# A change to a kernel

A Trainium2 kernel in Tile for eight cores. Each change is traced through the code before it is run; then its result is given, and at the end why.

## The inputs

From the reference program:

~~~python
D_MODEL = 1024
BATCH = 1
SEQ = 512
DEPTH = 2
D_MIX = D_MODEL
HEAD_DIM = 64
H_FOX = 6
FOX_W = H_FOX * HEAD_DIM
CONV_GROUPS = 4
CONV_W = CONV_GROUPS * HEAD_DIM
CONV_K = 3
H_MLA = 6
Q_LORA = 256
KV_LORA = 256
QK_NOPE = 64
QK_ROPE = 32
V_DIM = 64
MLA_W = H_MLA * V_DIM
N_OUT_HEADS = D_MIX // HEAD_DIM
IN_W = 3 * FOX_W + H_FOX + 3 * CONV_W + Q_LORA + KV_LORA + QK_ROPE
ROPE_THETA = 10000.0
Q_BLOCK = 128
D_FF = 2816
N_EXPERTS = 8
TOP_K = 2
D_EXPERT = 3584
MOE_BLOCK = 128
N_DENSE = (DEPTH + 1) // 2
N_MOE = DEPTH // 2
ALPHA = (2 * DEPTH) ** 0.25
BETA = (8 * DEPTH) ** -0.25
LN_EPS = 1e-5
RMS_EPS = 1e-6
kernel_name = 'hybrid_fox_conv_mla_deepnorm_moe'
_drawn_inputs = setup_float32
def setup_float32(seed: int = 0) -> dict:
    key = jax.random.key(0)
    ks = jax.random.split(key, 24)
    def nrm(k, shape, scale):
        return jax.random.normal(k, shape, jnp.float32) * scale
    return {
        'x': nrm(ks[0], (BATCH, SEQ, D_MODEL), 1.0),
        'c': nrm(ks[1], (BATCH, D_MODEL), 1.0),
        'w_mod': nrm(ks[2], (DEPTH, D_MODEL, 6 * D_MODEL), 0.3 * D_MODEL ** -0.5),
        'b_mod': nrm(ks[3], (DEPTH, 6 * D_MODEL), 0.02),
        'w_in': nrm(ks[4], (DEPTH, D_MODEL, IN_W), D_MODEL ** -0.5),
        'b_fgate': jnp.linspace(1.0, 5.0, H_FOX, dtype=jnp.float32)[None, :] + nrm(ks[5], (DEPTH, H_FOX), 0.1),
        'w_conv': nrm(ks[6], (DEPTH, CONV_K, CONV_W), CONV_K ** -0.5),
        'q_norm_g': 1.0 + nrm(ks[7], (DEPTH, Q_LORA), 0.02),
        'kv_norm_g': 1.0 + nrm(ks[8], (DEPTH, KV_LORA), 0.02),
        'w_uq': nrm(ks[9], (DEPTH, Q_LORA, H_MLA * (QK_NOPE + QK_ROPE)), Q_LORA ** -0.5),
        'w_ukv': nrm(ks[10], (DEPTH, KV_LORA, H_MLA * (QK_NOPE + V_DIM)), KV_LORA ** -0.5),
        'head_norm_g': 1.0 + nrm(ks[11], (DEPTH, D_MIX), 0.02),
        'w_o': nrm(ks[12], (DEPTH, D_MIX, D_MODEL), BETA * D_MIX ** -0.5),
        'ln1_g': 1.0 + nrm(ks[13], (DEPTH, D_MODEL), 0.02),
        'ln1_b': nrm(ks[14], (DEPTH, D_MODEL), 0.02),
        'ln2_g': 1.0 + nrm(ks[15], (DEPTH, D_MODEL), 0.02),
        'ln2_b': nrm(ks[16], (DEPTH, D_MODEL), 0.02),
        'ffn_w_gate': nrm(ks[17], (N_DENSE, D_MODEL, D_FF), D_MODEL ** -0.5),
        'ffn_w_up': nrm(ks[18], (N_DENSE, D_MODEL, D_FF), D_MODEL ** -0.5),
        'ffn_w_down': nrm(ks[19], (N_DENSE, D_FF, D_MODEL), BETA * D_FF ** -0.5),
        'router_w': nrm(ks[20], (N_MOE, D_MODEL, N_EXPERTS), D_MODEL ** -0.5),
        'exp_w_gate': nrm(ks[21], (N_MOE, N_EXPERTS, D_MODEL, D_EXPERT), D_MODEL ** -0.5),
        'exp_w_up': nrm(ks[22], (N_MOE, N_EXPERTS, D_MODEL, D_EXPERT), D_MODEL ** -0.5),
        'exp_w_down': nrm(ks[23], (N_MOE, N_EXPERTS, D_EXPERT, D_MODEL), BETA * D_EXPERT ** -0.5),
    }
def setup_float32(seed=0):
    import zlib
    import numpy as np
    out = dict(_drawn_inputs(seed))
    spreads = {}
    factors = {'q_norm_g': 8.0, 'kv_norm_g': 5.372, 'head_norm_g': 4.138}
    for name, (base, spread) in spreads.items():
        noise = np.random.default_rng([zlib.crc32(name.encode()), seed]).standard_normal(out[name].shape)
        drawn = base * np.exp(spread * noise) if base else spread * noise
        out[name] = jnp.asarray(drawn.astype(out[name].dtype))
    for name, factor in factors.items():
        out[name] = (out[name] * factor).astype(out[name].dtype)
    return out
def setup_inputs():
    return {k: jnp.asarray(v).astype(jnp.bfloat16) for k, v in setup_float32(0).items()}
~~~

## The kernel

This version passes the check below. Parts that the changes do not touch are left out, as marked.

~~~python
# ... lines 1 to 9 stand in the diff
ALPHA = 4.0 ** 0.25
GROUPS = [list(range(8))]
CORES = ("core_a", "core_b", "hbm")
def input_shard_spec():
    return {
        "x": (None, CORES, None),
        "w_mod": (None, None, CORES),
        "ffn_w_gate": (None, None, CORES),
        "ffn_w_up": (None, None, CORES),
        "ffn_w_down": (None, CORES, None),
        "exp_w_gate": (None, None, None, CORES),
        "exp_w_up": (None, None, None, CORES),
# ... lines 22 to 28 stand in the diff
    for p in range(3):
        for a in range(2):
            for j in range(3):
                base[32 * j + 2 * p + a, 256 + p * 128 + a * 64:256 + p * 128 + (a + 1) * 64] = 1.0
    mask = np.zeros((8, 128, 512), np.float32)
    for r in range(8):
        q = r * 64 + np.arange(64)
        m = np.where(np.arange(512)[None, :] <= q[:, None], 0.0, -1e30)
        mask[r, 0:64] = m
        mask[r, 64:128] = m
    inv = 10000.0 ** (-np.arange(0, 32, 2, dtype=np.float32) / np.float32(32))
    ang = np.arange(512, dtype=np.float32)[None, :] * inv[:, None].astype(np.float32)
    cos, sin = np.cos(ang), np.sin(ang)
    rope = np.zeros((8, 32, 2, 64), np.float32)
    for r in range(8):
        s = slice(r * 64, r * 64 + 64)
        rope[r, 0:16, 0] = cos[:, s]
# ... lines 46 to 82 stand in the diff
        for n, cnt in (("ln1_g", 16), ("ln1_b", 16), ("ln2_g", 16), ("ln2_b", 16), ("head_norm_g", 16),
                       ("q_norm_g", 4), ("kv_norm_g", 4)):
            nc.sync.dma_start(out=vecB[o:o + cnt, :], in_=ins[n].rearrange("l (k p) -> (l k) p", p=128))
            VB[n] = o
            o += cnt
        nc.sync.dma_start(out=vecB[o:o + 12, :], in_=ins["w_conv"].rearrange("l j (t p) -> (l j t) p", p=128))
# ... lines 89 to 98 stand in the diff
            w = {}
            w["in"] = wp.tile([128, 8, 2470], BF16, name="w_in", tag="w_in")
            src = ins["w_in"][l].rearrange("(k p) n -> p k n", p=128)
            for k in range(8):
                nc.sync.dma_start(out=w["in"][:, k, :], in_=src[:, k, :])
            w["uq"] = wp.tile([128, 2, 576], BF16, name="w_uq")
            nc.sync.dma_start(out=w["uq"][:], in_=ins["w_uq"][l].rearrange("(k p) n -> p k n", p=128))
            w["ukv"] = wp.tile([128, 2, 768], BF16, name="w_ukv")
            nc.sync.dma_start(out=w["ukv"][:], in_=ins["w_ukv"][l].rearrange("(k p) n -> p k n", p=128))
            w["o"] = wp.tile([128, 8, 1024], BF16, name="w_o", tag="w_o")
# ... lines 109 to 122 stand in the diff
        V.tensor_copy(idb[:], base[:, 0:128])
        blk = cp.tile([128, 128], BF16, name="blk")
# ... lines 125 to 130 stand in the diff
        V.memset(onesb[:], 1.0 / 1024)
        ones256 = cp.tile([128, 128], BF16, name="ones256")
        V.memset(ones256[:], 1.0 / 256)
        eps_ln = cp.tile([128, 1], F32, name="eps_ln")
        V.memset(eps_ln[:], 1e-5)
        eps_rms = cp.tile([128, 1], F32, name="eps_rms")
        V.memset(eps_rms[:], 1e-6)
        bfg32 = cp.tile([6, 2], F32, name="bfg32")
        V.tensor_copy(bfg32[:], bfg[:])
        pA = ps([128, 104], BF16)
        nc.tensor.transpose(pA[:], vecA[:], idb[0:104, 0:104])
        vA = cp.tile([128, 104], F32, name="vA")
        V.tensor_copy(vA[:], pA[:])
        pB = ps([128, 100], BF16)
# ... lines 145 to 152 left out
        xT = sp2.tile([128, 8, 64], F32, name="xT")
# ... lines 154 to 163 left out
        for l in range(2):
# ... lines 165 to 172 left out
            with tc.collective(replica_groups=GROUPS, shared_outs=[every[:]], sems=1) as cc:
                inc = cc.remote_dma_broadcast_einops(every[:], mine[:], remote_sem=cc.sems[0], repeat="R p f -> S p R f")
                cc.wait_inc(cc.sems[0], inc, acquire=[every[:]])
# ... lines 176 to 180 left out
        def chunk(l, c):
            return mods[l][:, c * 8:(c + 1) * 8]
        def bc(v, n=64):
            return v.unsqueeze(2).to_broadcast([v.shape[0], v.shape[1], n])
        def combine(g, b, scale, shift, name):
            A = cp.tile([128, 8], F32, name=name + "A")
            B = cp.tile([128, 8], F32, name=name + "B")
            V.tensor_tensor(A[:], g, scale, op=ALU.mult)
            V.tensor_tensor(B[:], b, scale, op=ALU.mult)
            V.tensor_tensor(B[:], B[:], shift, op=ALU.add)
            return A[:], B[:]
        def affine(n, A, B):
            h32 = sp.tile([128, 8, 64], F32, name="h32")
            V.tensor_tensor(h32[:], n, bc(A), op=ALU.mult)
            V.tensor_tensor(h32[:], h32[:], bc(B), op=ALU.add)
            hi = sp2.tile([128, 8, 64], F16, name="h_hi")
# ... lines 197 to 203 stand in the diff
            for k in range(8):
                mm(pm[:], lhsT=ones32[:], rhs=r[:, k, :], start=(k == 0), stop=(k == 7))
            mean = sp.tile([128, 64], F32, name="ln_mean")
            V.tensor_copy(mean[:], pm[:])
            V.tensor_tensor(r[:], r[:], mean[:].unsqueeze(1).to_broadcast([128, 8, 64]), op=ALU.subtract)
            sq = sp.tile([128, 8, 64], BF16, name="ln_sq")
            S.activation(sq[:], r[:], ACT.Square)
            pv = ps([128, 64])
            for k in range(8):
                mm(pv[:], lhsT=onesb[:], rhs=sq[:, k, :], start=(k == 0), stop=(k == 7))
            rstd = sp.tile([128, 64], F32, name="ln_rstd")
            S.activation(rstd[:], pv[:], ACT.Ln, bias=eps_ln[:])
            S.activation(rstd[:], rstd[:], ACT.Exp, scale=-0.5)
            V.tensor_tensor(r[:], r[:], rstd[:].unsqueeze(1).to_broadcast([128, 8, 64]), op=ALU.mult)
            return r
        def residual(n, g, b):
            x = sp2.tile([128, 8, 64], F32, name="xT")
# ... lines 221 to 223 left out
        def mixer(l, w, h32, hhi):
# ... lines 225 to 313 left out
            for src in (lhi, llo):
                for k in range(2):
                    mm(pVM[:], lhsT=src[:, 2 + k, :], rhs=ukv[:, k, :, 64:128], start=(i == 0), stop=(i == 3))
                    i += 1
            km = sp.tile([96, 6, 64], F16, name="km")
            V.tensor_copy(km[0:64], pKM[:])
            S.copy(vs[:, 384:768], pVM[:].rearrange("p h d -> p (h d)"))
            kr1 = sp.tile([96, 64], F32, name="kr1")
            kr2 = sp.tile([96, 64], F32, name="kr2")
            V.tensor_tensor(kr1[64:96], pR[64:96, :], rope[64:96, 0, :], op=ALU.mult)
            V.tensor_tensor(kr2[64:96], pR[96:128, :], rope[64:96, 1, :], op=ALU.mult)
            V.tensor_tensor(km[64:96], kr1[64:96].unsqueeze(1).to_broadcast([32, 6, 64]),
                            kr2[64:96].unsqueeze(1).to_broadcast([32, 6, 64]), op=ALU.add)
# ... lines 327 to 333 stand in the diff
                rs = cc.sems[0]
                for dst, src in ((lfa[:], lf[:]), (hla[:], halo[:]),
                                 (kfa[:].rearrange("p r a f -> p r (a f)"), kf[:].rearrange("p a f -> p (a f)")),
                                 (kma[:].rearrange("p r a f -> p r (a f)"), km[:].rearrange("p a f -> p (a f)")),
                                 (vsa[:], vs[:])):
                    tot += cc.remote_dma_broadcast_einops(dst, src, remote_sem=rs, repeat="R p f -> S p R f")
                cc.wait_inc(rs, tot, acquire=[kfa[:], kma[:], vsa[:], lfa[:], hla[:]])
            pQ = ps([128, 3, 64])
            for t in range(3):
                proj(pQ[:, t, :], t * 128, 128)
            qf = sp.tile([128, 3, 64], F16, name="qf")
            S.copy(qf[:], pQ[:])
            pQM = ps([128, 6, 64])
            for h in range(6):
                i = 0
                for src in (lhi, llo):
                    for k in range(2):
                        mm(pQM[:, h, :], lhsT=wq[:, k, h, :], rhs=src[:, k, :], start=(i == 0), stop=(i == 3))
                        i += 1
            qm = sp.tile([96, 6, 64], F16, name="qm")
            S.copy(qm[0:64], pQM[0:64])
            qr1 = sp.tile([96, 6, 64], F32, name="qr1")
            qr2 = sp.tile([96, 6, 64], F32, name="qr2")
            V.tensor_tensor(qr1[64:96], pQM[64:96], rope[64:96, 0, :].unsqueeze(1).to_broadcast([32, 6, 64]), op=ALU.mult)
# ... lines 358 to 368 stand in the diff
            V.tensor_tensor_scan(out=Fc[:], data0=mixer.ones6[:], data1=lfa[:].rearrange("p r f -> p (r f)"), initial=0.0,
                                 op0=ALU.mult, op1=ALU.add)
            G = sp.tile([6, 512], F32, name="G", tag="G")
            V.tensor_scalar(G[:], Fc[:], -8.0, None, op0=ALU.mult)
            V.tensor_copy(fst[0:6, :], G[:])
            V.tensor_tensor(G[:], G[:], fst[0:6, :], op=ALU.subtract)
            V.tensor_copy(fst[32:38, :], G[:])
            gm = sp.tile([6, 512], BF16, name="gm")
            V.tensor_copy(gm[:], G[:])
            V.tensor_tensor(fst[64:70, :], G[:], gm[:], op=ALU.subtract)
            oT = sp.tile([128, 8, 64], F32, name="oT")
            pOs = []
            for grp in range(2):
                pO = ps([128, 6, 64])
                pOs.append(pO)
                for p in range(3):
                    pS_ = ps([128, 8, 64])
                    for a in range(2):
                        o_ = pS_[a * 64:(a + 1) * 64]
                        if grp == 0:
                            mm(o_, lhsT=qf[a * 64:(a + 1) * 64, p, :], rhs=kfa[a * 64:(a + 1) * 64, :, p, :],
                               start=True, stop=False, skip_group_check=True)
                        else:
                            mm(o_, lhsT=qm[:, 2 * p + a, :], rhs=kma[:, :, 2 * p + a, :], start=True, stop=True)
# ... lines 393 to 399 stand in the diff
                    V.tensor_scalar(mx[:], mx[:], -sc, None, op0=ALU.mult)
                    pr = sp2.tile([128, 512], F16, name="pr")
                    S.activation(pr[:], sm[:], ACT.Exp, bias=mx[:], scale=sc)
                    pT = ps([64, 8, 128], F16)
                    for r in range(8):
                        nc.tensor.transpose(pT[:, r, :], pr[:, r * 64:(r + 1) * 64], id16[:])
                    pt = sp2.tile([64, 8, 128], F16, name="pt")
                    V.tensor_copy(pt[:], pT[:])
                    for a in range(2):
                        h = 2 * p + a
                        hv = grp * 384 + h * 64
                        for r in range(8):
                            mm(pO[0:64, h, :], lhsT=vsa[:, r, hv:hv + 64], rhs=pt[:, r, a * 64:(a + 1) * 64],
# ... lines 413 to 418 left out
                for a in range(2):
                    t0 = 0 if grp == 0 else 5
                    V.tensor_tensor(oT[a * 64:(a + 1) * 64, t0:t0 + 3, :],
                                    pO[0:64].rearrange("p (t a) f -> p a t f", a=2)[:, a],
                                    rd[:].rearrange("p (t a) f -> p a t f", a=2)[:, a], op=ALU.mult)
            V.tensor_copy(hz[:, 1:9, :], hla[:])
            V.tensor_copy(u[:, :, 0:2], hz[:, bass.ds(pid, 1), :].rearrange("p o (t j) -> p (o t) j", t=2))
            cw = vec("w_conv", l, 6)
            for t in range(2):
                cv = sp2.tile([128, 64], F32, name="cv")
                V.tensor_scalar(cv[:], u[:, t, 0:64], cw[:, t:t + 1], None, op0=ALU.mult)
                V.scalar_tensor_tensor(out=cv[:], in0=u[:, t, 1:65], scalar=cw[:, 2 + t:3 + t], in1=cv[:], op0=ALU.mult, op1=ALU.add)
                V.scalar_tensor_tensor(out=cv[:], in0=u[:, t, 2:66], scalar=cw[:, 4 + t:5 + t], in1=cv[:], op0=ALU.mult, op1=ALU.add)
                V.tensor_tensor(oT[:, 3 + t, :], cv[:], bg[:, t, :], op=ALU.mult)
            osq = sp.tile([128, 8, 64], BF16, name="osq")
# ... lines 434 to 440 stand in the diff
            on = sp.tile([128, 8, 64], F16, name="on")
            V.tensor_tensor(on[:], oT[:], ors[:], op=ALU.mult)
            pY = ps([128, 8, 64])
            for m in range(8):
                for t in range(8):
                    mm(pY[:, m, :], lhsT=w["o"][:, t, m * 128:(m + 1) * 128], rhs=on[:, t, :], start=(t == 0), stop=(t == 7))
            return pY
        hz = cp.tile([128, 9, 4], F32, name="hz")
        V.memset(hz[:], 0.0)
# ... lines 450 to 456 stand in the diff
            with tc.collective(replica_groups=GROUPS, shared_outs=outs_, sems=1) as cc:
                tot = cc.remote_dma_broadcast_einops(ha[:].rearrange("p r k f -> p r (k f)"), hhi[:].rearrange("p k f -> p (k f)"),
                                                     remote_sem=cc.sems[0], repeat="R p f -> S p R f")
                if extra is not None:
                    tot += cc.remote_dma_broadcast_einops(extra[0][:].rearrange("p r k f -> p r (k f)"),
                                                          extra[1][:].rearrange("p k f -> p (k f)"),
                                                          remote_sem=cc.sems[0], repeat="R p f -> S p R f")
                cc.wait_inc(cc.sems[0], tot, acquire=outs_)
            return ha
        def reduce_scatter(send):
            recv = ap.tile([128, 8, 512], F16, name="recv", tag="vsa")
            with tc.collective(replica_groups=GROUPS, shared_outs=[recv[:]], sems=1) as cc:
                inc = cc.remote_dma_broadcast_einops(recv[:], send[:], remote_sem=cc.sems[0], rearrange="R p S f -> S p R f")
                cc.wait_inc(cc.sems[0], inc, acquire=[recv[:]])
            pY = ps([128, 8, 64])
# ... lines 472 to 491 stand in the diff
        pY = mixer(0, W0, h32, hhi)
        n = layer_norm(pY[:], 0, chunk(0, 2), xT)
        A, B = combine(vec("ln1_g", 0, 8), vec("ln1_b", 0, 8), chunk(0, 4), chunk(0, 3), "c0")
# ... lines 495 to 509 stand in the diff
        A, B = combine(vec("ln2_g", 0, 8), vec("ln2_b", 0, 8), chunk(1, 1), chunk(1, 0), "c1")
        h32, hhi = affine(n[:], A, B)
        xT = residual(n, vec("ln2_g", 0, 8), vec("ln2_b", 0, 8))
        pY = mixer(1, W1, h32, hhi)
        n = layer_norm(pY[:], 1, chunk(1, 2), xT)
# ... lines 515 to 587 stand in the diff
        nc.sync.dma_start(out=outs[0][0].rearrange("(r p) d -> p r d", p=64), in_=xa[:])
~~~

## The check

Each version is built for the chip and then run in the instruction-level simulator with its race detector on. The run must end, and the outputs must be finite and agree with the reference within bounds. A version can fail by a data race, a semaphore race, a deadlock, NaN or inf, wrong values, a read of memory that it has not written, or a refusal by the build. The simulator fills memory that was never written with NaN and refuses most reads of bytes that still belong to an earlier tile. Tile gives a tile its slot at its first write; tiles of one tag take their slots in the order in which the code first writes them, while other ready work may be reordered; a deadlock over slots is found when the kernel is built. The race detector takes semaphore waits and drains, with what follows from them, as order. Queue order serves between TensorE's matmuls and transposes, except in the row-tile case below; on another engine it does not order a compute instruction's write after an earlier compute instruction's read, whatever the distance. It also counts as data races, when nothing orders them, two engines on one PSUM bank and 32-partition quadrant, reads included; two matmuls from different row tiles of one tiling mode into one bank and quadrant; and two Pool instructions in which different Q7 cores both read or both write the same 16 partitions, the cores being counted from each operand's start partition. A wait on an engine's compute instruction covers its earlier compute instructions. Most reads of SBUF or PSUM bytes last written under another tensor's name are refused, padding included.

## Change 1, to the kernel above

~~~diff
--- before.py
+++ after.py
@@ -1,9 +1,12 @@
 import numpy as np
 from concourse import mybir
+from concourse.dve_ops import TENSOR_MUL_SAT
 import concourse.bass as bass
 F32 = mybir.dt.float32
 F16 = mybir.dt.float16
 BF16 = mybir.dt.bfloat16
+I32 = mybir.dt.int32
+U32 = mybir.dt.uint32
 ACT = mybir.ActivationFunctionType
 ALU = mybir.AluOpType
 AX = mybir.AxisListType
@@ -22,7 +25,11 @@
         "exp_w_down": (None, None, CORES, None),
     }
 def _tables():
-    base = np.zeros((128, 640), np.float32)
+    base = np.zeros((128, 1232), np.float32)
+    base[0:64, 640:704] = np.triu(np.ones((64, 64)), 1)
+    base[:, 704:712] = np.arange(8)
+    base[0:64, 712:720] = np.arange(64)[:, None] + 64 * np.arange(8)[None, :]
+    base[:, 720:1232] = np.arange(512)
     base[:, 0:128] = np.eye(128)
     base[0:64, 128:192] = 1.0 / 64
     base[64:128, 192:256] = 1.0 / 64
@@ -46,37 +53,43 @@
         rope[r, 16:32, 0] = cos[:, s]
         rope[r, 0:16, 1] = sin[:, s]
         rope[r, 16:32, 1] = sin[:, s]
-    return base, mask.astype(np.float32), rope.astype(np.float32)
+    sio = np.zeros((8, 64, 128), np.float32) + 128 * np.arange(8)[:, None, None] + np.arange(128)
+    return base, mask.astype(np.float32), rope.astype(np.float32), sio.astype(np.float32)
 def kernel(tc, ins, outs):
     nc = tc.nc
     pid = nc.partition_id()
-    base_np, mask_np, rope_np = _tables()
+    base_np, mask_np, rope_np, sio_np = _tables()
     t_base = nc.inline_tensor(base_np, name="tbase")
     t_mask = nc.inline_tensor(mask_np, name="tmask")
     t_rope = nc.inline_tensor(rope_np, name="trope")
+    t_sio = nc.inline_tensor(sio_np, name="tsio")
     from contextlib import ExitStack
     with ExitStack() as st:
         cp = st.enter_context(tc.sbuf_pool(name="const", bufs=1))
-        wp = st.enter_context(tc.sbuf_pool(name="wts", bufs=1))
-        ap = st.enter_context(tc.sbuf_pool(name="act", bufs=1))
-        sp = st.enter_context(tc.sbuf_pool(name="small", bufs=1))
-        sp2 = st.enter_context(tc.sbuf_pool(name="small2", bufs=2))
+        eb = st.enter_context(tc.sbuf_pool(name="eb", bufs=2))
         pp = st.enter_context(tc.psum_pool(name="ps", bufs=8))
+        st1 = ExitStack()
+        wp = st1.enter_context(tc.sbuf_pool(name="wts", bufs=1))
+        ap = st1.enter_context(tc.sbuf_pool(name="act", bufs=1))
+        sp = st1.enter_context(tc.sbuf_pool(name="small", bufs=1))
+        sp2 = st1.enter_context(tc.sbuf_pool(name="small2", bufs=2))
+        def big():
+            return eb.tile([128, 11264], BF16, name="eb", tag="eb")
         def ps(shape, dt=F32):
             return pp.tile(shape, dt, tag="ps", name="ps")
         mm = nc.tensor.matmul
         V = nc.vector
         S = nc.scalar
         nc.scalar.preload_act_table_set("natural_log_exp_and_others")
-        x_tok = ap.tile([64, 1024], BF16, name="x_tok")
+        x_tok = ap.tile([64, 1024], BF16, name="x_tok", tag="xtok")
         nc.sync.dma_start(out=x_tok[:], in_=ins["x"][0])
         vecA = cp.tile([104, 128], BF16, name="vecA")
         nc.sync.dma_start(out=vecA[96:104, :], in_=ins["c"][0].rearrange("(k p) -> k p", p=128))
         nc.sync.dma_start(out=vecA[0:96, :], in_=ins["b_mod"].rearrange("l (g p) -> (l g) p", p=128))
-        base = cp.tile([128, 640], F32, name="base")
+        base = cp.tile([128, 1232], F32, name="base")
         nc.sync.dma_start(out=base[:], in_=t_base[:, :])
-        wm = [wp.tile([128, 8, 768], BF16, name="wmod0", tag="wmod")]
-        nc.sync.dma_start(out=wm[0][:], in_=ins["w_mod"][0].rearrange("(k p) n -> p k n", p=128))
+        wm = [big()[:, 0:6144].rearrange("p (k n) -> p k n", k=8)]
+        nc.sync.dma_start(out=wm[0], in_=ins["w_mod"][0].rearrange("(k p) n -> p k n", p=128))
         vecB = cp.tile([100, 128], BF16, name="vecB")
         o = 0
         VB = {}
@@ -89,10 +102,12 @@
         VB["w_conv"] = o
         bfg = cp.tile([6, 2], BF16, name="bfg")
         nc.sync.dma_start(out=bfg[:], in_=ins["b_fgate"].rearrange("l h -> h l"))
-        mask = cp.tile([128, 512], F32, name="mask")
+        mask = ap.tile([128, 512], F32, name="mask")
         nc.sync.dma_start(out=mask[:], in_=t_mask[bass.ds(pid, 1), :, :].rearrange("o p f -> (o p) f"))
         rope = cp.tile([96, 2, 64], F32, name="rope")
         nc.sync.dma_start(out=rope[64:96], in_=t_rope[bass.ds(pid, 1)].rearrange("o p a f -> (o p) a f"))
+        siota = cp.tile([64, 128], F32, name="siota")
+        nc.sync.dma_start(out=siota[:], in_=t_sio[bass.ds(pid, 1)].rearrange("o p f -> (o p) f"))
         rtr = cp.tile([128, 8, 8], BF16, name="rtr")
         nc.sync.dma_start(out=rtr[:], in_=ins["router_w"][0].rearrange("(k p) e -> p k e", p=128))
         def load_mixer_weights(l):
@@ -109,14 +124,27 @@
             nc.sync.dma_start(out=w["o"][:], in_=ins["w_o"][l].rearrange("(k p) n -> p k n", p=128))
             return w
         W0 = load_mixer_weights(0)
-        wm.append(wp.tile([128, 8, 768], BF16, name="wmod1", tag="wmod"))
-        nc.sync.dma_start(out=wm[1][:], in_=ins["w_mod"][1].rearrange("(k p) n -> p k n", p=128))
-        wfg = wp.tile([128, 8, 352], BF16, name="wfg", tag="wfg")
-        nc.sync.dma_start(out=wfg[:], in_=ins["ffn_w_gate"][0].rearrange("(k p) n -> p k n", p=128))
-        wfu = wp.tile([128, 8, 352], BF16, name="wfu", tag="wfu")
-        nc.sync.dma_start(out=wfu[:], in_=ins["ffn_w_up"][0].rearrange("(k p) n -> p k n", p=128))
-        wfd = wp.tile([88, 4, 1024], BF16, name="wfd", tag="wfd")
-        nc.sync.dma_start(out=wfd[:], in_=ins["ffn_w_down"][0].rearrange("(j p) n -> p j n", p=88))
+        wm.append(big()[:, 0:6144].rearrange("p (k n) -> p k n", k=8))
+        nc.sync.dma_start(out=wm[1], in_=ins["w_mod"][1].rearrange("(k p) n -> p k n", p=128))
+        ffn = big()
+        wfg = ffn[:, 0:2816].rearrange("p (k n) -> p k n", k=8)
+        wfu = ffn[:, 2816:5632].rearrange("p (k n) -> p k n", k=8)
+        wfd = ffn[:, 5632:8704].rearrange("p (j n) -> p j n", j=3)
+        nc.sync.dma_start(out=wfg, in_=ins["ffn_w_gate"][0].rearrange("(k p) n -> p k n", p=128))
+        nc.sync.dma_start(out=wfu, in_=ins["ffn_w_up"][0].rearrange("(k p) n -> p k n", p=128))
+        nc.sync.dma_start(out=wfd[:, 0:2], in_=ins["ffn_w_down"][0][0:256].rearrange("(j p) n -> p j n", p=128))
+        nc.sync.dma_start(out=wfd[0:96, 2], in_=ins["ffn_w_down"][0][256:352])
+        def load_expert(e, t):
+            wgu = t[:, 0:7168].rearrange("p (k n) -> p k n", k=8)
+            wd = t[:, 7168:11264].rearrange("p (j n) -> p j n", j=4)
+            nc.sync.dma_start(out=wgu[:, :, 0:448], in_=ins["exp_w_gate"][0, e].rearrange("(k p) n -> p k n", p=128))
+            up = ins["exp_w_up"][0, e].rearrange("(k p) n -> p k n", p=128)
+            nc.sync.dma_start(out=wgu[:, :, 512:896], in_=up[:, :, 0:384])
+            nc.sync.dma_start(out=wgu[:, :, 448:512], in_=up[:, :, 384:448])
+            nc.sync.dma_start(out=wd[:, 0:3], in_=ins["exp_w_down"][0, e, 0:384].rearrange("(j p) n -> p j n", p=128))
+            nc.gpsimd.memset(wd[64:128, 3], 0.0)
+            nc.sync.dma_start(out=wd[0:64, 3], in_=ins["exp_w_down"][0, e, 384:448])
+            return wgu, wd
         id16 = cp.tile([128, 128], F16, name="id16")
         V.tensor_copy(id16[:], base[:, 0:128])
         idb = cp.tile([128, 128], BF16, name="idb")
@@ -125,6 +153,15 @@
         V.tensor_copy(blk[:], base[:, 128:256])
         sel = cp.tile([96, 3, 128], BF16, name="sel")
         V.tensor_copy(sel[:], base[0:96, 256:640].rearrange("p (a b) -> p a b", a=3))
+        tri = cp.tile([64, 64], BF16, name="tri")
+        V.tensor_copy(tri[:], base[0:64, 640:704])
+        one1 = cp.tile([64, 64], BF16, name="one1")
+        V.memset(one1[:], 1.0)
+        ones8 = cp.tile([64, 8], F32, name="ones8")
+        V.memset(ones8[:], 1.0)
+        iota8 = base[0:64, 704:712]
+        tokid = base[0:64, 712:720]
+        tiota = base[:, 720:1232]
         ones32 = cp.tile([128, 128], F32, name="ones32")
         V.memset(ones32[:], 1.0 / 1024)
         onesb = cp.tile([128, 128], BF16, name="onesb")
@@ -197,7 +234,7 @@
             V.tensor_copy(hi[:], h32[:])
             return h32, hi
         def layer_norm(y, l, gate, xT):
-            r = sp.tile([128, 8, 64], F32, name="ln_r")
+            r = sp.tile([128, 8, 64], F32, name="ln_r", tag="Fc")
             V.tensor_tensor(r[:], y, bc(gate), op=ALU.mult)
             V.scalar_tensor_tensor(out=r[:], in0=xT[:], scalar=ALPHA, in1=r[:], op0=ALU.mult, op1=ALU.add)
             pm = ps([128, 64])
@@ -327,7 +364,7 @@
             kfa = ap.tile([128, 8, 3, 64], F16, name="kfa")
             kma = ap.tile([96, 8, 6, 64], F16, name="kma")
             vsa = ap.tile([64, 8, 768], F16, name="vsa", tag="vsa")
-            lfa = ap.tile([6, 8, 64], F32, name="lfa")
+            lfa = ap.tile([6, 8, 64], F32, name="lfa", tag="xtok")
             hla = ap.tile([128, 8, 4], F32, name="hla")
             with tc.collective(replica_groups=GROUPS, shared_outs=[kfa[:], kma[:], vsa[:], lfa[:], hla[:]], sems=1) as cc:
                 tot = 0
@@ -358,11 +395,11 @@
             V.tensor_tensor(qr2[64:96], pQM[96:128], rope[64:96, 1, :].unsqueeze(1).to_broadcast([32, 6, 64]), op=ALU.mult)
             V.tensor_tensor(qm[64:96], qr1[64:96], qr2[64:96], op=ALU.add)
             Fc = sp.tile([6, 512], F32, name="Fc", tag="Fc")
-            ones6 = cp.tile([6, 512], F32, name="ones6")
+            ones6 = ap.tile([6, 512], F32, name="ones6")
             if l == 0:
                 V.memset(ones6[:], 1.0)
                 mixer.ones6 = ones6
-                fst = cp.tile([96, 512], BF16, name="fst")
+                fst = ap.tile([96, 512], BF16, name="fst")
                 V.memset(fst[:], 0.0)
                 mixer.fst = fst
             fst = mixer.fst
@@ -393,7 +430,7 @@
                     if grp == 0:
                         mm(pS_[:], lhsT=sel[:, p, :], rhs=fst[:], start=False, stop=True, skip_group_check=True)
                     sc = 0.125 if grp == 0 else 96.0 ** -0.5
-                    sm = sp2.tile([128, 512], F32, name="sm")
+                    sm = sp2.tile([128, 512], F32, name="sm", tag="sm")
                     V.tensor_tensor(sm[:], pS_[:].rearrange("p r f -> p (r f)"), mask[:], op=ALU.add)
                     mx = sp2.tile([128, 1], F32, name="mx")
                     V.reduce_max(mx[:], sm[:], axis=AX.X)
@@ -434,7 +471,7 @@
             S.activation(osq[:], oT[:], ACT.Square)
             pN = ps([128, 8, 64])
             mm(pN[:], lhsT=blk[:], rhs=osq[:], start=True, stop=True)
-            ors = sp.tile([128, 8, 64], F32, name="ors")
+            ors = sp.tile([128, 8, 64], F32, name="ors", tag="G")
             S.activation(ors[:], pN[:], ACT.Ln, bias=eps_rms[:])
             S.activation(ors[:], ors[:], ACT.Exp, scale=-0.5)
             V.tensor_tensor(ors[:], ors[:], bc(vec("head_norm_g", l, 8)), op=ALU.mult)
@@ -450,7 +487,7 @@
         ones16 = cp.tile([128, 64], F16, name="ones16")
         V.memset(ones16[:], 1.0)
         def exchange_h(hhi, extra=None):
-            ha = ap.tile([128, 8, 8, 64], F16, name="ha")
+            ha = ap.tile([128, 8, 8, 64], F16, name="ha", tag="vsa")
             outs_ = [ha[:]]
             if extra is not None:
                 outs_.append(extra[0][:])
@@ -472,20 +509,18 @@
             for r in range(8):
                 mm(pY[:], lhsT=id16[:], rhs=recv[:, r, :], start=(r == 0), stop=(r == 7))
             return pY
-        def gate_up(wg, wu, ha, n, width, wts=None):
-            t = sp.tile([128, 4, 512], F16, name="t_ff")
-            for j in range(n):
+        def ffn_hidden(wg, wu, ha):
+            t = sp.tile([128, 3, 512], F16, name="t_ff")
+            for j, width in enumerate((128, 128, 96)):
                 pg = ps([128, 8, 64])
                 pu = ps([128, 8, 64])
+                c0 = j * 128
                 for k in range(8):
-                    mm(pg[0:width], lhsT=wg[:, k, j * width:(j + 1) * width], rhs=ha[:, :, k, :], start=(k == 0), stop=(k == 7))
+                    mm(pg[0:width], lhsT=wg[:, k, c0:c0 + width], rhs=ha[:, :, k, :], start=(k == 0), stop=(k == 7))
                 for k in range(8):
-                    mm(pu[0:width], lhsT=wu[:, k, j * width:(j + 1) * width], rhs=ha[:, :, k, :], start=(k == 0), stop=(k == 7))
-                sg = sp2.tile([128, 512], F32, name="sg")
+                    mm(pu[0:width], lhsT=wu[:, k, c0:c0 + width], rhs=ha[:, :, k, :], start=(k == 0), stop=(k == 7))
+                sg = sp2.tile([128, 512], F32, name="sg", tag="sm")
                 S.activation(sg[0:width], pg[0:width].rearrange("p r f -> p (r f)"), ACT.Silu)
-                if wts is not None:
-                    V.tensor_tensor(sg[0:width].rearrange("p (r f) -> p r f", r=8), sg[0:width].rearrange("p (r f) -> p r f", r=8),
-                                    wts[0:width], op=ALU.mult)
                 V.tensor_tensor(t[0:width, j, :], sg[0:width], pu[0:width].rearrange("p r f -> p (r f)"), op=ALU.mult)
             return t
         h32, hhi = affine(xT[:], chunk(0, 1), chunk(0, 0))
@@ -495,15 +530,16 @@
         h32, hhi = affine(n[:], A, B)
         xT = residual(n, vec("ln1_g", 0, 8), vec("ln1_b", 0, 8))
         W1 = load_mixer_weights(1)
+        EW = [load_expert(e, big()) for e in range(2)]
         nc.scalar.preload_act_table_set("silu_and_others")
         ha = exchange_h(hhi)
-        t = gate_up(wfg, wfu, ha, 4, 88)
+        t = ffn_hidden(wfg, wfu, ha)
         nc.scalar.preload_act_table_set("natural_log_exp_and_others")
-        send = wp.tile([128, 8, 8, 64], F16, name="send", tag="wmod")
+        send = ap.tile([128, 8, 8, 64], F16, name="send")
         for m in range(8):
             pd = ps([128, 8, 64])
-            for j in range(4):
-                mm(pd[:], lhsT=wfd[:, j, m * 128:(m + 1) * 128], rhs=t[0:88, j, :], start=(j == 0), stop=(j == 3))
+            for j, width in enumerate((128, 128, 96)):
+                mm(pd[:], lhsT=wfd[0:width, j, m * 128:(m + 1) * 128], rhs=t[0:width, j, :], start=(j == 0), stop=(j == 2))
             (V.tensor_copy if m % 2 else S.copy)(send[:, :, m, :], pd[:])
         pY = reduce_scatter(send[:].rearrange("p s m f -> p s (m f)"))
         n = layer_norm(pY[:], 0, chunk(0, 5), xT)
@@ -515,73 +551,195 @@
         A, B = combine(vec("ln1_g", 1, 8), vec("ln1_b", 1, 8), chunk(1, 4), chunk(1, 3), "c2")
         h32, hhi = affine(n[:], A, B)
         xT = residual(n, vec("ln1_g", 1, 8), vec("ln1_b", 1, 8))
+        xT1 = cp.tile([128, 8, 64], F32, name="xT1")
+        nc.gpsimd.tensor_copy(xT1[:], xT[:])
+        pay = cp.tile([64, 4], F32, name="pay")
+        htok = cp.tile([64, 1024], BF16, name="htok")
         pl = ps([64, 8])
         for k in range(8):
             mm(pl[:], lhsT=hhi[:, k, :], rhs=rtr[:, k, :], start=(k == 0), stop=(k == 7))
+        pT = ps([64, 8, 128], F16)
+        for k in range(8):
+            nc.tensor.transpose(pT[:, k, :], hhi[:, k, :], id16[:])
         lg = sp.tile([64, 8], F32, name="lg")
         V.tensor_copy(lg[:], pl[:])
         m8 = sp.tile([64, 8], F32, name="m8")
         V.max(out=m8[:], in_=lg[:])
-        w1 = sp.tile([64, 4], F32, name="w1")
+        mi = sp.tile([64, 8], U32, name="mi")
+        V.max_index(out=mi[:], in_max=m8[:], in_values=lg[:])
+        w1 = sp.tile([64, 2], F32, name="w1")
         V.tensor_tensor(w1[:, 0:1], m8[:, 1:2], m8[:, 0:1], op=ALU.subtract)
         S.activation(w1[:, 1:2], w1[:, 0:1], ACT.Exp)
-        V.tensor_scalar(w1[:, 2:3], w1[:, 1:2], 1.0, None, op0=ALU.add)
-        V.reciprocal(w1[:, 2:3], w1[:, 2:3])
-        V.tensor_tensor(w1[:, 3:4], w1[:, 1:2], w1[:, 2:3], op=ALU.mult)
-        wa = sp.tile([64, 8], F32, name="wa")
-        V.tensor_scalar(wa[:], lg[:], m8[:, 0:1], w1[:, 2:3], op0=ALU.is_equal, op1=ALU.mult)
-        wb = sp.tile([64, 8], F32, name="wb")
-        V.tensor_scalar(wb[:], lg[:], m8[:, 1:2], w1[:, 3:4], op0=ALU.is_equal, op1=ALU.mult)
-        V.tensor_tensor(wa[:], wa[:], wb[:], op=ALU.add)
-        wrep = sp.tile([64, 8, 128], F16, name="wrep", tag="G")
-        V.tensor_copy(wrep[:], wa[:].unsqueeze(2).to_broadcast([64, 8, 128]))
-        pw = ps([128, 8, 64])
+        S.copy(htok[:], pT[:].rearrange("p k f -> p (k f)"))
+        V.tensor_copy(pay[:, 0:2], mi[:, 0:2])
+        V.tensor_scalar(pay[:, 2:3], w1[:, 1:2], 1.0, None, op0=ALU.add)
+        V.reciprocal(pay[:, 2:3], pay[:, 2:3])
+        V.tensor_tensor(pay[:, 3:4], w1[:, 1:2], pay[:, 2:3], op=ALU.mult)
+        st1.close()
+        mp = st.enter_context(tc.sbuf_pool(name="moe", bufs=1))
+        sp = st.enter_context(tc.sbuf_pool(name="small3", bufs=1))
+        sp2 = st.enter_context(tc.sbuf_pool(name="small4", bufs=2))
+        EW += [load_expert(e, mp.tile([128, 11264], BF16, name=f"eb{e}")) for e in (2, 3)]
+        pall = sp.tile([64, 8, 4], F32, name="pall")
+        hall = mp.tile([64, 8, 1024], BF16, name="hall", tag="send")
+        nc.scalar.preload_act_table_set("silu_and_others")
+        with tc.collective(replica_groups=GROUPS, shared_outs=[pall[:], hall[:]], sems=2) as cc:
+            i0 = cc.remote_dma_broadcast_einops(pall[:], pay[:], remote_sem=cc.sems[0], repeat="R p f -> S p R f")
+            i1 = cc.remote_dma_broadcast_einops(hall[:], htok[:], remote_sem=cc.sems[1], repeat="R p f -> S p R f")
+            cc.wait_inc(cc.sems[0], i0, acquire=[pall[:]])
+            cc.wait_inc(cc.sems[1], i1, acquire=[hall[:]])
+        mk = sp.tile([64, 2, 8, 8], F32, name="mk")
+        for c in range(2):
+            V.tensor_tensor(mk[:, c], iota8.unsqueeze(1).to_broadcast([64, 8, 8]),
+                            pall[:, :, c:c + 1].to_broadcast([64, 8, 8]), op=ALU.is_equal)
+        mall = sp.tile([64, 8, 8], BF16, name="mall")
+        V.tensor_tensor(mall[:], mk[:, 0], mk[:, 1], op=ALU.add)
+        pP = ps([64, 8, 8])
+        mm(pP[:], lhsT=tri[:], rhs=mall[:], start=True, stop=False, skip_group_check=True)
+        for R in range(7):
+            mm(pP[:, R + 1:8, :], lhsT=one1[0:64, 0:64], rhs=mall[:, R, :].unsqueeze(1).to_broadcast([64, 7 - R, 8]),
+               start=False, stop=(R == 6), skip_group_check=True)
+        pC = ps([64, 8])
+        for R in range(8):
+            mm(pC[:], lhsT=one1[0:64, 0:64], rhs=mall[:, R, :], start=(R == 0), stop=(R == 7))
+        tot = sp.tile([64, 3, 8], F32, name="tot")
+        V.tensor_copy(tot[:, 0], pC[:])
+        V.tensor_tensor_scan(out=tot[:, 1], data0=ones8[:], data1=tot[:, 0], initial=0.0, op0=ALU.mult, op1=ALU.add)
+        V.tensor_tensor(tot[:, 1], tot[:, 1], tot[:, 0], op=ALU.subtract)
+        V.tensor_scalar(tot[:, 2], tot[:, 0], 1.0, None, op0=ALU.max)
+        cnt = sp.tile([1, 2, 8], I32, name="cnt")
+        V.tensor_copy(cnt[:], tot[0:1, 1:3])
+        pos = sp.tile([64, 8, 8], F32, name="pos")
+        V.tensor_tensor(pos[:], pP[:], tot[:, 1].unsqueeze(1).to_broadcast([64, 8, 8]), op=ALU.add)
+        sl = sp.tile([64, 2, 8], F32, name="sl")
+        for c in range(2):
+            V.tensor_tensor(mk[:, c], mk[:, c], pos[:], op=ALU.mult)
+        V.tensor_reduce(sl[:], mk[:], axis=AX.X, op=ALU.add)
+        oh1 = sp.tile([64, 8, 128], BF16, name="oh1", tag="oh1")
+        oh = sp.tile([64, 8, 128], BF16, name="oh", tag="oh")
+        for R in range(8):
+            V.tensor_scalar(oh1[:, R, :], siota[:], sl[:, 0, R:R + 1], None, op0=ALU.is_equal)
+            V.scalar_tensor_tensor(out=oh[:, R, :], in0=siota[:], scalar=sl[:, 1, R:R + 1], in1=oh1[:, R, :],
+                                   op0=ALU.is_equal, op1=ALU.add)
+        xb = sp.tile([128, 8, 128], BF16, name="xb", tag="xb")
+        for half in range(2):
+            px = ps([128, 4, 128])
+            for kk in range(4):
+                k = half * 4 + kk
+                for R in range(8):
+                    mm(px[:, kk, :], lhsT=hall[:, R, k * 128:(k + 1) * 128], rhs=oh[:, R, :], start=(R == 0), stop=(R == 7))
+            (S.copy if half else V.tensor_copy)(xb[:, half * 4:half * 4 + 4, :], px[:])
+        wtk = sp.tile([64, 8, 4], F16, name="wtk")
+        nc.gpsimd.memset(wtk[:], 0.0)
+        nc.gpsimd.tensor_copy(wtk[:, :, 0], tokid)
+        nc.gpsimd.tensor_copy(wtk[:, :, 1], pall[:, :, 3])
+        nc.gpsimd.tensor_tensor(wtk[:, :, 3], pall[:, :, 2], pall[:, :, 3], op=ALU.subtract)
+        pI = ps([128, 2])
+        for R in range(8):
+            mm(pI[:], lhsT=oh[:, R, :], rhs=wtk[:, R, 0:2], start=(R == 0), stop=False)
+        for R in range(8):
+            mm(pI[:], lhsT=oh1[:, R, :], rhs=wtk[:, R, 2:4], start=False, stop=(R == 7))
+        sinf = sp.tile([128, 2], F32, name="sinf")
+        V.tensor_copy(sinf[:], pI[:])
+        xs = mp.tile([128, 8, 1536], BF16, name="xs", tag="xs")
+        sall = sp.tile([128, 8, 2], F32, name="sall")
+        nc.gpsimd.memset(xs[:, :, 1024:1536], 0.0)
+        with tc.collective(replica_groups=GROUPS, shared_outs=[xs[:], sall[:]], sems=1) as cc:
+            inc = 0
+            for k in range(8):
+                inc += cc.remote_dma_broadcast_einops(xs[:, k, 0:1024].rearrange("p (R s) -> p R s", R=8), xb[:, k, :],
+                                                      remote_sem=cc.sems[0], repeat="R p s -> S p R s")
+            inc += cc.remote_dma_broadcast_einops(sall[:], sinf[:], remote_sem=cc.sems[0], repeat="R p s -> S p R s")
+            cc.wait_inc(cc.sems[0], inc, acquire=[xs[:], sall[:]])
+        wsc = mp.tile([128, 8, 512], F16, name="wsc")
+        for b in range(8):
+            nc.gpsimd.tensor_scalar(wsc[:, b, :], tiota, sall[:, b, 0:1], sall[:, b, 1:2], op0=ALU.is_equal, op1=ALU.mult)
+        def width(eng, e, i):
+            r = eng.value_load(cnt[0:1, 1, e:e + 1], min_val=1, max_val=512)
+            h = eng.shape_register(i)
+            eng.move_shape([h], [[(1, r)]])
+            return h
+        tex = [mp.tile([128, 4, 512], BF16, name=f"t_ex{i}") for i in range(2)]
+        for i in range(2):
+            nc.gpsimd.memset(tex[i][64:128, 3, :], 0.0)
+        npe = [width(nc.tensor, e, e) for e in range(8)]
+        send = mp.tile([128, 8, 1536], F16, name="send", tag="send")
         for e in range(8):
-            mm(pw[:, e, :], lhsT=wrep[:, e, :], rhs=id16[0:64, 0:64], start=True, stop=True)
-        wmine = sp.tile([128, 8, 64], F16, name="wmine")
-        V.tensor_copy(wmine[:], pw[:])
-        wall = ap.tile([128, 8, 8, 64], F16, name="wall", tag="vsa")
-        nc.scalar.preload_act_table_set("silu_and_others")
-        ha = exchange_h(hhi, extra=(wall, wmine))
-        yacc = wp.tile([128, 8, 512], F32, name="yacc", tag="w_o")
-        for e in range(8):
-            if e % 2 == 0:
-                ex = wp.tile([128, 11264], BF16, name="ex", tag="w_in")
-                wg = ex[:, 0:3584].rearrange("p (k n) -> p k n", k=8)
-                wu = ex[:, 3584:7168].rearrange("p (k n) -> p k n", k=8)
-                wd = ex[0:112, 7168:11264].rearrange("p (j n) -> p j n", j=4)
-            else:
-                wg = wp.tile([128, 8, 448], BF16, name="wg", tag="wfg")[:]
-                wu = wp.tile([128, 8, 448], BF16, name="wu", tag="wfu")[:]
-                wd = wp.tile([112, 4, 1024], BF16, name="wd", tag="wfd")[:]
-            nc.sync.dma_start(out=wg, in_=ins["exp_w_gate"][0, e].rearrange("(k p) n -> p k n", p=128))
-            nc.sync.dma_start(out=wu, in_=ins["exp_w_up"][0, e].rearrange("(k p) n -> p k n", p=128))
-            nc.sync.dma_start(out=wd, in_=ins["exp_w_down"][0, e].rearrange("(j p) n -> p j n", p=112))
-            t = gate_up(wg, wu, ha, 4, 112, wts=wall[:, :, e, :])
+            if e >= 4:
+                EW.append(load_expert(e, big()))
+            wgu, wd = EW[e]
+            n_p = npe[e]
+            n_a = width(nc.scalar, e, e % 2)
+            n_v = width(nc.vector, e, e % 2)
+            base_v = nc.vector.value_load(cnt[0:1, 0, e:e + 1], min_val=0, max_val=1024)
+            xe = sp2.tile([128, 8, 512], BF16, name="xe")
+            V.tensor_copy(xe[:], xs[:, :, bass.ds(base_v, 512)])
+            t = tex[e % 2]
+            for j in range(4):
+                if j < 3:
+                    pg, pu = ps([128, 512]), ps([128, 512])
+                    for p_, c0 in ((pg, j * 128), (pu, 512 + j * 128)):
+                        for k in range(8):
+                            mm(p_[:].shape_from_register(n_p), lhsT=wgu[:, k, c0:c0 + 128],
+                               rhs=xe[:, k, :].shape_from_register(n_p), start=(k == 0), stop=(k == 7))
+                    g_, u_, w_ = pg[:], pu[:], 128
+                else:
+                    pg = ps([128, 512])
+                    for k in range(8):
+                        mm(pg[:].shape_from_register(n_p),
+                           lhsT=wgu[:, k, 384:512],
+                           rhs=xe[:, k, :].shape_from_register(n_p), start=(k == 0), stop=(k == 7))
+                    g_, u_, w_ = pg[0:64], pg[64:128], 64
+                sg = sp2.tile([128, 512], F16, name="sg")
+                S.activation(sg[0:w_].shape_from_register(n_a), g_.shape_from_register(n_a), ACT.Silu)
+                V.custom_op(TENSOR_MUL_SAT, out=t[0:w_, j, :].shape_from_register(n_v), in0=sg[0:w_].shape_from_register(n_v),
+                            in1=u_.shape_from_register(n_v), s0=3.0e38, s1=-3.0e38)
+            ye = sp.tile([128, 8, 512], F16, name="ye")
+            if e < 1:
+                nc.gpsimd.memset(ye[:], 0.0)
             for m in range(8):
-                pd = ps([128, 8, 64])
+                pd = ps([128, 512])
                 for j in range(4):
-                    mm(pd[:], lhsT=wd[:, j, m * 128:(m + 1) * 128], rhs=t[0:112, j, :], start=(j == 0), stop=(j == 3))
-                if e == 0:
-                    V.tensor_copy(yacc[:, m, :], pd[:].rearrange("p r f -> p (r f)"))
+                    mm(pd[:].shape_from_register(n_p), lhsT=wd[:, j, m * 128:(m + 1) * 128],
+                       rhs=t[:, j, :].shape_from_register(n_p), start=(j == 0), stop=(j == 3))
+                if m % 2:
+                    S.activation(ye[:, m, :].shape_from_register(n_a), pd[:].shape_from_register(n_a), ACT.Copy)
                 else:
-                    V.tensor_tensor(yacc[:, m, :], yacc[:, m, :], pd[:].rearrange("p r f -> p (r f)"), op=ALU.add)
+                    V.tensor_copy(ye[:, m, :].shape_from_register(n_v), pd[:].shape_from_register(n_v))
+            V.tensor_copy(send[:, :, bass.ds(base_v, 512)], ye[:])
         nc.scalar.preload_act_table_set("natural_log_exp_and_others")
-        send = wp.tile([128, 8, 8, 64], F16, name="send", tag="wmod")
-        for m in range(8):
-            V.tensor_copy(send[:, :, m, :], yacc[:, m, :].rearrange("p (r f) -> p r f", r=8))
-        pY = reduce_scatter(send[:].rearrange("p s m f -> p s (m f)"))
-        n = layer_norm(pY[:], 1, chunk(1, 5), xT)
-        xo = sp.tile([128, 8, 64], F32, name="xo", tag="Fc")
+        yr = mp.tile([128, 8, 1024], F16, name="yr", tag="xs")
+        with tc.collective(replica_groups=GROUPS, shared_outs=[yr[:]], sems=1) as cc:
+            inc = cc.remote_dma_broadcast_einops(yr[:], send[:, :, 0:1024], remote_sem=cc.sems[0], rearrange="R p S f -> S p R f")
+            cc.wait_inc(cc.sems[0], inc, acquire=[yr[:]])
+        ys = sp.tile([128, 8, 128], F16, name="ys", tag="xb")
+        for half in range(2):
+            pq = ps([128, 4, 128])
+            for b in range(4):
+                for r in range(8):
+                    c0 = (half * 4 + b) * 128
+                    mm(pq[:, b, :], lhsT=yr[:, r, c0:c0 + 128], rhs=id16[:], start=(r == 0), stop=(r == 7))
+            (S.copy if half else V.tensor_copy)(ys[:, half * 4:half * 4 + 4, :], pq[:])
+        po = ps([128, 512])
+        for b in range(8):
+            mm(po[:], lhsT=ys[:, b, :], rhs=wsc[:, b, :], start=(b == 0), stop=(b == 7))
+        yo = sp.tile([128, 8, 64], F16, name="yo")
+        V.tensor_copy(yo[:], po[:].rearrange("p (r f) -> p r f", r=8))
+        yT = sp.tile([128, 8, 64], F16, name="yT")
+        with tc.collective(replica_groups=GROUPS, shared_outs=[yT[:]], sems=1) as cc:
+            inc = cc.remote_dma_broadcast_einops(yT[:], yo[:], remote_sem=cc.sems[0], rearrange="R p S f -> S p R f")
+            cc.wait_inc(cc.sems[0], inc, acquire=[yT[:]])
+        n = layer_norm(yT[:], 1, chunk(1, 5), xT1)
+        xo = sp.tile([128, 8, 64], F32, name="xo", tag="oh1")
         V.tensor_tensor(xo[:], n[:], bc(vec("ln2_g", 1, 8)), op=ALU.mult)
         xb = sp.tile([128, 8, 64], BF16, name="xb")
         V.tensor_tensor(xb[:], xo[:], bc(vec("ln2_b", 1, 8)), op=ALU.add)
         pT = ps([64, 8, 128], BF16)
         for k in range(8):
             nc.tensor.transpose(pT[:, k, :], xb[:, k, :], idb[:])
-        xs = sp.tile([64, 1024], BF16, name="xs")
+        xs = sp.tile([64, 1024], BF16, name="xsend", tag="oh")
         V.tensor_copy(xs[:], pT[:].rearrange("p k f -> p (k f)"))
-        xa = wp.tile([64, 8, 1024], BF16, name="xa", tag="w_in")
+        xa = mp.tile([64, 8, 1024], BF16, name="xa", tag="xs")
         with tc.collective(replica_groups=GROUPS, shared_outs=[xa[:]], sems=1) as cc:
             inc = cc.remote_dma_broadcast_einops(xa[:], xs[:], remote_sem=cc.sems[0], repeat="R p f -> S p R f")
             cc.wait_inc(cc.sems[0], inc, acquire=[xa[:]])
~~~

### Trace

1. The hunks in order.
 - Imports and `_tables`: `base` widens to 1232 columns (triangle, expert iota, token ids, token iota), and a slot iota `sio` is added.
 - Pools: `eb` (2 slots of 22528 B) takes the modulation and FFN weights and those of experts 0, 1 and 4 to 7. `st1` holds `wts`, `act`, `small` and `small2`, which close before the MoE.
 - `mask`, `ones6` and `fst` move to `ap`. Tags are shared: `xtok`, `Fc`, `G`, `sm`, and `ha` on `vsa`.
 - `load_expert`: packed weights, a Pool zero fill and six DMAs.
 - FFN: widths become 128, 128, 96, and `send` moves to `ap`.
 - Routing: `max_index`, payload `pay`, tokens `htok`, residual copy `xT1`.
 - MoE: two broadcasts, slot positions, gather, an exchange of `xs`, eight experts with register-held widths, staging tile `ye`, then `send`, `yr`, `po`, `yT`.
 - Tail: tiles are retagged.

2. Slots of `eb`. The order of first writes is wm0, wm1, ffn, EW0, EW1, then experts 4 to 7. With two slots, ffn needs wm0 released, EW0 needs wm1, EW1 needs ffn, and expert 4 needs EW0. Can the Pool fill of EW1, `nc.gpsimd.memset(wd[64:128, 3], 0.0)`, stand in front of the exchange that the FFN needs? The fill cannot be placed before ffn is released, and the exchange does not use that tag, so it may be placed first. No cycle is found.

3. Shared tags. `ln_r` is 8·64·4 = 2048 B, equal to `Fc` at 512·4. `Fc` is read before the layer norm starts, and each `n` before the MoE is used by `affine` and `residual` before the next `Fc` write. `ors` is written after `G` is read into `fst`. `ha` (8192 B) fits in the `vsa` slot (12288 B) and is first written after `vsa` is read; `recv` follows it. `lfa` follows `x_tok`, both 2048 B. These close.

4. Expert packing. Gate is in columns 0 to 447, up 384 to 447 in columns 448 to 511, and up 0 to 383 in columns 512 to 895. For j = 3 the stationary slice `wgu[:, k, 384:512]` gives gate on PSUM partitions 0 to 63 and up on 64 to 127, matching `g_` and `u_`. The custom op has one PSUM input and one SBUF input, which the Trainium skill's PSUM page allows (at most one tensor input from PSUM). `wd[64:128, 3]` is zero and `tex[i][64:128, 3, :]` is zero, so the full K = 128 contraction is sound there. The `tex` tiles are allocated once, so their zeros stay under their own names.

5. FFN widths: 128 + 128 + 96 = 352, and `wfd[0:96, 2]` is read only as `wfd[0:width]`. It closes.

6. Routing sums. `pP` counts earlier tokens by `tri` and by lower ranks; `tot[:, 1]` is the exclusive sum over experts. The 512 tokens with two experts each fill slots 0 to 1023. The first matmul into `pP` covers all 64 columns with its start flag, so later partial-width matmuls add to written columns. `oh` selects both choices and `oh1` the first; `wtk` gives w2 and then adds w1 − w2 for the first choice. Token ids up to 511 are exact in fp16.

7. Exchange of `xs`. Columns 1024 to 1535 are zeroed by Pool, and columns 0 to 1023 arrive on one semaphore whose wait takes the total of nine broadcasts. With `base_v` at most 1024, `xs[:, :, bass.ds(base_v, 512)]` ends at 1536 at most, so `xe` is written whole from written bytes.

8. Closed pools. After `st1.close()` the code reads `pay`, `htok`, `xT1`, `base`, `siota`, all in `cp`. The allocation of `mods` is in left-out lines and is not judged. `layer_norm` picks up the rebound `sp`.

9. Space after the close, in bytes per partition. `mp`: 45056 + 24576 + 24576 + 8192 + 8192 = 110592. `eb`: 45056. `small4`: 2·(8192 + 1024) = 18432. `small3`: `ye` 8192 plus about 13184. The visible `cp` is about 15000. The total is near 210500 against about 208 KiB, with a few hundred bytes of hidden constants likely. It appears to fit, though the hidden lines prevent an exact sum.

10. The loop's staging tile. The lines are `ye = sp.tile([128, 8, 512], F16, name="ye")`, `if e < 1: nc.gpsimd.memset(ye[:], 0.0)`, writes into `ye[:, m, :].shape_from_register(n_a)` or `(n_v)`, and `V.tensor_copy(send[:, :, bass.ds(base_v, 512)], ye[:])`. Is every byte of `ye[:]` written under its own tile before the copy?
 - Trip e = 0: the memset writes 512 columns of each m, then about 128 columns (1024/8 on average) are overwritten. The copy reads only this tile's bytes.
 - Trip e = 1: `sp.tile` is called again. The pool has one slot for this name, so the new tile takes the bytes of trip 0's tile at its first write. No memset runs. With width n near 128, each m has columns 0 to n−1 written, and n to 511, about 384 columns, still belong to trip 0's tile.
 - The copy then reads all 512 columns of all eight m. Only a width of exactly 512 would fill them, and that requires every token to choose expert 1.
 - Trip e = 4 and trip e = 7 do the same with earlier trips' bytes.

11. Does anything close that suspicion numerically? The stale columns are finite. In `send`, the tail of expert e is overwritten from the next base on, and the tail of expert 7 lands from column 1024, outside `send[:, :, 0:1024]`. Values would therefore be right. The stated check, however, refuses most reads of bytes that still belong to an earlier tile, whatever becomes of them. The memset on trip 0 initialises the memory but not the tile of trip 1.

12. Remaining places. `send[:, m, slot]` scattered over dim 1 sends model block m to core m; `yr` is summed over ranks, `po` weights slots into tokens, and `yT` returns blocks to token owners. PSUM reads of `pg`, `pu`, `pd` use the same register width as the matmuls that wrote them. ScalarE and VectorE on one `pg` bank at j = 3 are ordered through `sg`.

13. Weighing. Values and slot order hold on the printed lines; space is narrow but seems to fit. The copy of `ye[:]` on the second expert is met on every schedule, since its width is below 512 for ordinary routing. One uncertainty is whether the ownership mark follows the register-held shape or the full static pattern. The forecast is a refused read of the earlier `ye` tile's bytes at e = 1.

Verdict before the run: it reads memory that it has not written, or goes out of bounds (chance of passing: 30 in 100).

### Result

The version read memory that it had not written, or went out of bounds.

~~~text
concourse.bass_interp.WorkerFailure: Worker process crashed during simulation: 1 (exit code 1), 2 (exit code 1), 3 (exit code 1), 4 (exit code 1), 5 (exit code 1), 6 (exit code 1), 7 (exit code 1), 8 (exit code 1)
Worker 1 raised RuntimeError: Attempt to read data for sbuf tensor ye_2788 (id: 259) accessed memory that's potentially conflicting with
- ye_2627 (line 697, id: 253)
(The other workers' errors are in this exception's `raised`, and on stderr.)
~~~

## Trying a fix

Step 10 found this fault: at trip 1 `ye_2788` (id 259) is copied whole over bytes still owned by trip 0's `ye_2627` (id 253, line 697). A repair can keep those bytes under one name: one zeroed tile before the loop, like `tex`, still needs only one fill.

~~~diff
--- before.py
+++ after.py
@@ -663,4 +663,6 @@
         for i in range(2):
             nc.gpsimd.memset(tex[i][64:128, 3, :], 0.0)
+        ye = sp.tile([128, 8, 512], F16, name="ye")
+        nc.gpsimd.memset(ye[:], 0.0)
         npe = [width(nc.tensor, e, e) for e in range(8)]
         send = mp.tile([128, 8, 1536], F16, name="send", tag="send")
@@ -695,7 +697,4 @@
                 V.custom_op(TENSOR_MUL_SAT, out=t[0:w_, j, :].shape_from_register(n_v), in0=sg[0:w_].shape_from_register(n_v),
                             in1=u_.shape_from_register(n_v), s0=3.0e38, s1=-3.0e38)
-            ye = sp.tile([128, 8, 512], F16, name="ye")
-            if e < 1:
-                nc.gpsimd.memset(ye[:], 0.0)
             for m in range(8):
                 pd = ps([128, 512])
~~~

Every trip now writes and copies one tile, whose 512 columns per m are written from the first fill on. Stale tails stay finite and are overwritten by the next expert or land beyond column 1024. The slot and its 8192 bytes are unchanged. A fault hidden behind the stop remains possible: the fills that start at partition 64 use other Q7 cores than full-height Pool writes. Passing is still more likely than not. Chance of passing: 69 in 100.

The patched version passed the check.

The run confirms that one tile for all trips satisfies the check; the patched version was not run on a chip. The engines still copy the same stale tails, so the patch settles ownership rather than changing what is computed. It keeps the single fill and gives up nothing of the change but a tile per trip. The hidden fault feared for the fills from partition 64 did not show.

## Why change 1 failed

The deciding rule is the check's own: most reads of bytes still owned by an earlier tile are refused. Before the change `yacc` stood outside the expert loop and was written at full width on trip 0.

By the code a chip would get right numbers either way: each finite tail is overwritten from the next expert's base, and the last one's starts at column 1024, outside `send[:, :, 0:1024]` (not run on a chip).

The trace in hindsight. The forecast was right. Step 10 decided it, and step 11 rightly separated the harmless values from the refused read; the passing run bears both out. One count is false: step 1 gives `load_expert` six DMAs, and the code has five `nc.sync.dma_start` calls there; nothing rests on it. Recounted: 1024/8 = 128 columns written on average, 384 left; `ye` is 8·512·2 = 8192 B; `mp` sums to 110592. The first result settles step 13's doubt: ownership follows the bytes a register-held shape really writes. It also settles the space doubt of step 9, which rested partly on hidden constants and an approximate `small3` figure, since the build got through to simulation. Step 2's slot order closes likewise, as the program was built. Step 8 left `mods` to unprinted lines; the patched version's pass shows no fault there.

To carry over. When a tile allocated inside a loop is filled whole only on the first trip and afterwards only in part, as through register-held shapes, compare the full-width read with what that trip's own tile wrote; even a one-slot pool does not carry the earlier fill over to the new tile.
